# A change to a kernel

A Trainium2 kernel in raw Bass. Each change is traced through the code before it is run; then its result is given, and at the end why.

## The inputs

From the reference program:

~~~python
D_MODEL = 1024
BATCH = 1
SEQ = 256
DEPTH = 2
HEAD_DIM = 64
MIX_WIDTH = D_MODEL
DIFF_WIDTH = MIX_WIDTH // 2
DIFF_HEADS = DIFF_WIDTH // (2 * HEAD_DIM)
SWA_WIDTH = MIX_WIDTH - DIFF_WIDTH
SWA_Q_HEADS = SWA_WIDTH // HEAD_DIM
SWA_KV_HEADS = 2
SWA_GROUP = SWA_Q_HEADS // SWA_KV_HEADS
WINDOW = 128
BLOCK = 128
D_FF = ((8 * D_MODEL // 3 + 127) // 128) * 128
ROPE_THETA = 10000.0
ALPHA = (2.0 * DEPTH) ** 0.25
BETA = (8.0 * DEPTH) ** -0.25
LN_EPS = 1e-5
RMS_EPS = 1e-5
DQ = DIFF_HEADS * 2 * HEAD_DIM
DK = DIFF_HEADS * 2 * HEAD_DIM
DV = DIFF_HEADS * 2 * HEAD_DIM
SQ = SWA_Q_HEADS * HEAD_DIM
SK = SWA_KV_HEADS * HEAD_DIM
SV = SWA_KV_HEADS * HEAD_DIM
IN_COLS = DQ + DK + DV + SQ + SK + SV
CHUNK = 64
D_A = D_MODEL // 2
S5_H = 16
S5_G = D_A // S5_H
S5_P = 64
DT_MIN = 1e-3
DT_MAX = 1e-1
D_B = D_MODEL - D_A
POOL_WINDOWS = (2, 4, 8, 16)
POOL_GROUPS = len(POOL_WINDOWS)
POOL_C = D_B // POOL_GROUPS
SB_HEADS = 16
SB_HEAD_DIM = D_MODEL // SB_HEADS
TOP_K = 2
def setup_inputs(seed=0):
    out = dict(first_inputs(seed))
    for name, value in second_inputs(seed + 1).items():
        if name != "x":
            out[name + "_2"] = value
    return out
def setup_inputs(seed=0):
    import zlib
    import numpy as np
    out = dict(_drawn_inputs(seed))
    spreads = {}
    factors = {'swa_sink': 8.0,
     's5_lambda_re_2': 8.0,
     's5_b_im_2': 2.894,
     's5_c_re_2': 2.69,
     's5_c_im_2': 3.368,
     'ln_ffn_g_2': 3.963}
    for name, (base, spread) in spreads.items():
        noise = np.random.default_rng([zlib.crc32(name.encode()), seed]).standard_normal(out[name].shape)
        drawn = base * np.exp(spread * noise) if base else spread * noise
        out[name] = jnp.asarray(drawn.astype(out[name].dtype))
    for name, factor in factors.items():
        out[name] = (out[name] * factor).astype(out[name].dtype)
    return out
~~~

## The kernel

This version passes the check below. Parts that the changes do not touch are left out, as marked.

~~~python
import math
from contextlib import ExitStack, contextmanager
import numpy as np
import concourse.bass as bass
from concourse import mybir
ALU = mybir.AluOpType
ACT = mybir.ActivationFunctionType
F32 = mybir.dt.float32
F32R = mybir.dt.float32r
I32 = mybir.dt.int32
AX_X = mybir.AxisListType.X
P = 128
T = 256
TT = T // P
D = 1024
KD = D // P
DEPTH = 2
# ... lines 18 to 27 left out
HD = 64
# ... lines 29 to 33 left out
N_EXPERTS = 16
D_EXPERT = 512
EXPERT_STEPS = D_EXPERT // HALF
# ... lines 37 to 41 left out
S5_TILES = G5 * P5 // P
POOL_WINDOWS = (2, 4, 8, 16)
SLOTS = P
# ... lines 45 to 49 left out
TP_MID = float(np.float32(TWO_PI - TP_HI) * 1.0)
TP_MID = math.floor((TWO_PI - TP_HI) * 2.0 ** 21) / 2.0 ** 21
# ... lines 52 to 58 stand in the diff
    def __call__(self, sem, k=1):
# ... lines 60 to 66 left out
        before = dict(self.n)
# ... lines 68 to 81 left out
class FeedForward(Gated):
# ... lines 83 to 86 left out
    def gate_up(self, i, j, u):
        at = 2 * i + j
# ... lines 89 to 92 left out
    def down(self, i, j):
        at = 2 * i + j
# ... lines 95 to 99 left out
        ins = [w.rearrange("e (u k p) (j c) -> u j e p k c", p=P, u=2, c=HALF) for w in (w1, w3)]
# ... lines 101 to 103 left out
        e, half = i + j // EXPERT_STEPS, j % EXPERT_STEPS
# ... lines 105 to 111 left out
def program(nc, a, out):
    with ExitStack() as ctx:
# ... lines 114 to 117 left out
        def sem(name):
            return ctx.enter_context(nc.semaphore(name))
# ... lines 120 to 123 left out
        xt_hi = sb("xt_hi", [P, KD, T], F32R)
        xt_lo = sb("xt_lo", [P, KD, T], F32R)
# ... lines 126 to 135 left out
        cst = sb("cst", [P, C_END])
# ... lines 137 to 142 left out
        pool_w = sb("pool_w", [P, 4, P])
        rw_hi = sb("rw_hi", [P, KD, N_EXPERTS], F32R)
        rw_lo = sb("rw_lo", [P, KD, N_EXPERTS], F32R)
        before = sb("before", [P, N_EXPERTS, N_EXPERTS])
        half_pi = sb("half_pi", [P, 1])
        position = sb("position", [P, TT], I32)
        work = nc.alloc_sbuf_tensor_at("work", [P, 14336], F32, offset=WORK_AT)
        slot_mem = nc.alloc_sbuf_tensor_at("slot_mem", [P, 11744], F32R, offset=WORK_AT)
        overflow = sb("overflow", [P, 1], I32)
        y_bank = [[bank(f"y{t}{c}") for c in range(2)] for t in range(TT)]
        h_bank = [bank(f"h{t}") for t in range(TT)]
        turn_bank = [bank(f"turn{t}") for t in range(TT)]
# ... lines 155 to 158 left out
        const_loaded = sem("const_loaded")
        const_made = sem("const_made")
        gb_loaded = sem("gb_loaded")
        x_loaded = sem("x_loaded")
        first_half = sem("first_half")
# ... lines 164 to 173 left out
        xt_hi_ready = sem("xt_hi_ready")
        xt_lo_ready = sem("xt_lo_ready")
        tile_taken = sem("tile_taken")
        dve_link = sem("dve_link")
        act_link = sem("act_link")
        pool_link = sem("pool_link")
# ... lines 180 to 183 left out
        lam_sums = sem("lam_sums")
        lam_exps = sem("lam_exps")
        row_ready = sem("row_ready")
# ... lines 187 to 203 left out
        s5_loaded = sem("s5_loaded")
# ... lines 205 to 207 left out
        wide_turned = sem("wide_turned")
        wide_copied = sem("wide_copied")
        turns_ready = sem("turns_ready")
        trig_ready = sem("trig_ready")
        bu_ready = sem("bu_ready")
        scan_ready = sem("scan_ready")
# ... lines 214 to 219 stand in the diff
        routed = sem("routed")
# ... lines 221 to 227 left out
        all_half = [sem(f"all_half{l}") for l in range(DEPTH)]
        slots_ready = [sem(f"slots_ready{l}") for l in range(DEPTH)]
        gathered = [sem(f"gathered{l}") for l in range(DEPTH)]
        xe_ready = [sem(f"xe_ready{l}") for l in range(DEPTH)]
        first_gates = [sem(f"first_gates{l}") for l in range(DEPTH)]
        turn_taken = [sem(f"turn_taken{l}") for l in range(DEPTH)]
        last_out = [sem(f"last_out{l}") for l in range(DEPTH)]
        ye_hi_ready = [sem(f"ye_hi_ready{l}") for l in range(DEPTH)]
        ye_lo_ready = [sem(f"ye_lo_ready{l}") for l in range(DEPTH)]
        block = ctx.enter_context(nc.Block())
        ff = [[FeedForward(a["ffn1_w_in"][l], a["ffn1_w_out"][l]), FeedForward(a["ffn2_w_in"][l], a["ffn2_w_out"][l])]
# ... lines 239 to 243 left out
        def _(sp):
            seen = Tally(sp)
            n = [0]
            def load(*pieces):
                s = n[0] % RAW
                if n[0] >= RAW:
                    sp.wait_ge(lo_ready, seen(lo_ready))
                k = pieces[0].shape[1]
                dst = raw[s][:, :].rearrange("p (k c) -> p k c", k=k)
                c = UNIT // k // len(pieces)
                for q, src in enumerate(pieces):
                    sp.dma_start(dst[:, :, q * c:(q + 1) * c], src).then_inc(unit_loaded[s], 32 // len(pieces))
                n[0] += 1
# ... lines 257 to 298 left out
        def carve(tensor, at, *dims):
            n = int(np.prod(dims))
            v = tensor[:, at:at + n]
            if len(dims) == 1:
                return v
            names = "abcd"[:len(dims)]
# ... lines 305 to 311 stand in the diff
        kt1 = carve(work, 7680, 6, T)
# ... lines 313 to 327 left out
        ab_row = carve(work, 2048, TT, D)
# ... lines 329 to 335 stand in the diff
        n5 = carve(work, 12288, 2, 2, T)
        st5 = carve(work, 13312, 2, 2, T)
        b_nat = carve(work, 8192, 2, 16, 16)
        bb_wide = carve(work, 8704, 2, 16, 32)
# ... lines 340 to 346 stand in the diff
        sub_g = carve(params, 512, DEPTH, P)
        sink = carve(params, 768, DEPTH, SWA_Q)
        router_w = carve(params, 784, KD, N_EXPERTS)
        router_b = carve(params, 912, N_EXPERTS)
        lam_re, lam_im, log_dt = (carve(params, 928 + 16 * i, S5_TILES) for i in range(3))
        pool_scale = carve(params, 976, 4)
        d_skip = carve(params, 980, 4)
        N_LOADS = 14
        lam = carve(small, 0, DEPTH)
        lam_e = carve(small, 2, DEPTH, 2)
# ... lines 357 to 390 left out
        def _(pool):
            seen = Tally(pool)
            def link(ins):
                ins.then_inc(pool_link, 1)
                pool.wait_ge(pool_link, seen(pool_link))
            def load(dst, src, to=const_loaded):
                pool.dma_start(dst, src, allow_slow_non_contiguous=True).then_inc(to, 16)
# ... lines 398 to 444 left out
            for l in range(DEPTH):
# ... lines 446 to 453 left out
                if l == DEPTH - 1:
# ... lines 455 to 457 left out
                    pool.affine_select(out=tri_ones[:, 0:P], in_=tri_ones[:, 0:P], compare_op=ALU.not_equal,
                                       fill=-ELSEWHERE, base=0, pattern=[[-1, P]], channel_multiplier=1)\
                        .then_inc(const_made, 1)
# ... lines 461 to 466 stand in the diff
                else:
                    next_ln(a["ln_mix_g_2"][0], a["ln_mix_b_2"][0])
            def load_p(l):
                load(h[:, :, :], a["p_2"][l, 0].rearrange("(t p) c -> p t c", p=P), p_loaded)
            load_p(0)
            for i in range(S5_TILES):
                q, b = i % 4, i % 2
                pool.wait_ge(scan_ready, seen(scan_ready))
# ... lines 475 to 499 stand in the diff
# ... lines 500 to 510 left out
        def _(pe):
# ... lines 512 to 520 left out
            def tile(banks, parts=2, half=None):
                for u in range(parts):
                    w = unit(KD // parts)
                    width = UNIT // (KD // parts)
                    for t in range(TT):
                        for k in range(KD // parts):
                            mm = mm3(pe, banks[t][:, 0:width], xt_part(u * (KD // parts) + k, t), (w[0][:, k], w[1][:, k]),
                                     u == 0 and k == 0, u == parts - 1 and k == KD // parts - 1)
                        if t == 0 and u == parts - 1 and half is not None:
                            mm.then_inc(half, 1)
                    mm.then_inc(unit_used, 1)
# ... lines 532 to 556 left out
            def gated(w, half=first_half):
                def step(j):
                    tile(h_bank, half=half)
                    if j > 0:
                        down(j == 1, False)
                    turn_h()
                for j in range(w.peeled + 1):
                    step(j)
                with seen.loop(w.rounds, [(lo_ready, 6), (h_ready, 2 * TT), (ht_lo_ready, 2)]):
                    step(w.peeled + 1)
                    step(w.peeled + 2)
                n[0] += 6 * (w.rounds - 1)
                down(False, True)
# ... lines 570 to 583 left out
            def turn_rows(get, pairs, b0=0):
                for r in range(pairs):
                    b = (b0 + r) % 2
                    if r >= 2:
                        pe.wait_ge(col_ready, seen(col_ready))
                    for m in range(2):
                        for t in range(TT):
                            mm = pe.transpose(turn_bank[b][:, m * T + t * P:m * T + (t + 1) * P], get(2 * r + m, t),
                                              ident[:, :])
                    mm.then_inc(row_turned, 1)
                pe.wait_ge(col_ready, seen(col_ready, min(2, pairs)))
# ... lines 595 to 646 left out
            def stick_breaking():
# ... lines 648 to 669 left out
                def pv(i):
                    pe.wait_ge(pt_ready, seen(pt_ready))
                    pair, t = i // 2, i % 2
                    for c in range(2):
                        head = 2 * pair + c
                        at = (pair % 2) * T + t * P
                        for k in range(t + 1):
                            mm = pe.matmul(banks[pair // 2][HD * c:HD * c + HD, at:at + P],
# ... lines 678 to 681 left out
                pe.wait_ge(zm_ready, seen(zm_ready, 2))
# ... lines 683 to 690 stand in the diff
                    if r >= 2:
                        pe.wait_ge(wide_copied, seen(wide_copied))
                    for c in range(4):
# ... lines 694 to 696 left out
                            block = c_wide[:, r % 2, c, :]
# ... lines 698 to 705 stand in the diff
                        pe.wait_ge(scan_ready, seen(scan_ready))
                    for ri in range(2):
                        mm = pe.matmul(h_bank[i % 2][:, ri * T:(ri + 1) * T], bb_t[32 * q:32 * q + 32, ri, c, :],
                                       ab_t[32 * q:32 * q + 32, c, :], start=True, stop=True)
                    mm.then_inc(bu_ready, 1)
                def outputs(i):
                    c, q = i // 4, i % 4
                    pe.wait_ge(st_ready, seen(st_ready, 2))
                    for ri in range(2):
# ... lines 715 to 738 stand in the diff
                for t in range(TT):
# ... lines 740 to 766 left out
            def gathered_experts(l):
                turn, into_h, z = turn_bank[0], h_bank[0], (h_bank[1], turn_bank[1])
                def gather(q, b, dst):
                    for part in range(2):
                        for m in range(2):
                            at = (2 * part + m) * SLOTS
# ... lines 773 to 878 left out
        def _(act):
            seen = Tally(act)
            n = [0]
            def link(ins):
                ins.then_inc(act_link, 1)
                act.wait_ge(act_link, seen(act_link))
            def split(times=1):
                for _ in range(times):
                    s, r = n[0] % SPLIT, n[0] % RAW
                    act.wait_ge(unit_loaded[r], seen(unit_loaded[r], 32))
                    if n[0] >= SPLIT:
                        act.wait_ge(unit_used, seen(unit_used))
                    act.activation(hi[s][:, :], raw[r][:, :], ACT.Copy).then_inc(hi_ready, 1)
# ... lines 892 to 898 stand in the diff
                    split(1 if j == 0 else 2)
                    act.wait_ge(half, seen(half))
                    silu(0)
                    act.wait_ge(unit_used, seen.ahead(unit_used, 2 if j == 0 else 1))
                    silu(1)
                    split()
                    act.wait_ge(h_turned, seen(h_turned))
                    act.activation(ht_hi[:, :, :].rearrange("p k t -> p (k t)"), turn_bank[0][:, :], ACT.Copy)\
# ... lines 907 to 912 stand in the diff
                n[0] += 6 * (w.rounds - 1)
                if w is not moe[-1]:
                    split()
            def turned_to_xt():
                for t in range(TT):
                    for b in range(2):
                        act.wait_ge(x_turned, seen(x_turned))
                        act.activation(xt_hi[:, 4 * b:4 * b + 4, t * P:(t + 1) * P],
                                       turn_bank[b][:, :].rearrange("p (k t) -> p k t", k=4), ACT.Copy)\
                            .then_inc(xt_hi_ready, 1)
            def turned_rows(dsts):
                for r, dst in enumerate(dsts):
                    act.wait_ge(row_turned, seen(row_turned))
                    src = turn_bank[r % 2][:, :].rearrange("p (m t) -> p m t", m=2)
                    if len(dst.shape) == 3:
                        ins = act.activation(dst, src, ACT.Copy)
                    else:
                        for c in range(2):
# ... lines 931 to 937 stand in the diff
                act.wait_ge(act_link, seen(act_link))
                act.activation(rope[:, 0], rot[:, 0, 0:TT * HD].rearrange("p (t d) -> p t d", t=TT), ACT.Sin,
                               bias=half_pi[:, 0:1], scale=-1.0).then_inc(sines, 1)
            def hybrid(l):
                split(9)
                turned_rows([qz1[:, 0:2], qz1[:, 2:4], kt1[:, 0:2], kt1[:, 2:4], qz1[:, 4:6], qz1[:, 6:8], kt1[:, 4:6]])
                def exps(i):
                    b = i % 2
                    act.wait_ge(neg_ready, seen(neg_ready))
                    for c in range(2):
                        src = h_bank[b][:, c * T:(c + 1) * T] if i < 8 else e1[:, b, c]
# ... lines 949 to 953 left out
                def copies(i):
                    act.wait_ge(prob_turned, seen(prob_turned))
                    width = T if i < 8 else 2 * T
                    act.activation(pt1[:, i % 2, 0:width], turn_bank[i % 2][:, 0:width], ACT.Copy).then_inc(pt_ready, 1)
# ... lines 958 to 972 left out
            def stick_breaking():
                for j in range(6):
                    split(2)
                    if 1 <= j <= 4:
                        dst = (qz2, kt2)[(j - 1) // 2]
# ... lines 978 to 980 left out
                def logs(i):
# ... lines 982 to 986 left out
                    act.activation(v, v, ACT.Ln, bias=1.0).then_inc(sp_ready, 1)
                def weights(i):
                    b, n_keys = i % 2, (i % 2 + 1) * P
                    act.wait_ge(arg_ready, seen(arg_ready))
                    act.activation(w2[:, b, :, 0:n_keys], zm[:, b, :, 0:n_keys], ACT.Exp).then_inc(w_ready, 1)
                def copies(i):
                    act.wait_ge(prob_turned, seen(prob_turned))
                    for c in range(2):
                        at = slice(c * T, c * T + (i % 2 + 1) * P)
# ... lines 996 to 1005 left out
                for b in range(4):
                    act.activation(xt_hi[:, 2 * b:2 * b + 2, :],
# ... lines 1008 to 1016 stand in the diff
                act.wait_ge(s5_dve, seen(s5_dve))
# ... lines 1018 to 1038 stand in the diff
                act.activation(g5, g5, ACT.Sigmoid, scale=GELU_C).then_inc(s5_act, 1)
                act.wait_ge(s5_dve, seen(s5_dve))
                act.activation(xt_hi[:, 0:4, :], y5, ACT.Copy).then_inc(xt_hi_ready, 1)
                split()
                wait_units()
                for b in range(2):
                    act.activation(g5[:, 2 * b:2 * b + 2, :], h_bank[b][:, :].rearrange("p (m t) -> p m t", m=2),
# ... lines 1046 to 1056 stand in the diff
                    act.activation(rw_hi[:, :, :], router_w, ACT.Copy).then_inc(rw_hi_ready, 1)
# ... lines 1058 to 1060 left out
                for t in range(TT):
                    act.activation(xr[:, 0, t], x[:, t, :], ACT.Copy).then_inc(x_high, 1)
# ... lines 1063 to 1082 left out
            def gathered_experts(l):
# ... lines 1084 to 1091 left out
                def step(e, s, prev=True, next_=True):
# ... lines 1093 to 1104 left out
                    act.activation(ht_hi[:, :, 0:SLOTS], turn_bank[0][:, 0:2 * SLOTS].rearrange("p (k c) -> p k c", k=2),
                                   ACT.Copy).then_inc(ht_hi_ready, 1)
# ... lines 1107 to 1126 left out
                if l < DEPTH - 1:
# ... lines 1128 to 1144 stand in the diff
                turned_to_xt()
                before_experts(l)
                experts(l)
                if l < DEPTH - 1:
                    turned_to_xt()
        @block.vector
        def _(dve):
            seen = Tally(dve)
            n = [0]
            def link(ins):
                ins.then_inc(dve_link, 1)
                dve.wait_ge(dve_link, seen(dve_link))
            def split(times=1):
                for _ in range(times):
                    s, r = n[0] % SPLIT, n[0] % RAW
                    dve.wait_ge(hi_ready, seen(hi_ready))
                    dve.tensor_tensor(lo[s][:, :], raw[r][:, :], hi[s][:, :].bitcast(F32), ALU.subtract)\
                        .then_inc(lo_ready, 1)
                    n[0] += 1
            def wait_units():
                dve.wait_ge(unit_used, n[0] - AHEAD)
            def low_h():
                dve.wait_ge(ht_hi_ready, seen(ht_hi_ready))
# ... lines 1168 to 1174 stand in the diff
                        dve.wait_ge(gate_ready, seen(gate_ready))
                        up = h_bank[t][:, HALF:2 * HALF]
                        if w.experts:
                            e = i + j // EXPERT_STEPS
                            g = gates[:, t, e:e + 1] if isinstance(e, int) else gates[:, t, bass.ds(e, 1)]
                            ins = dve.scalar_tensor_tensor(out=h[:, t], in0=up, scalar=g, in1=gate_act[:, t],
                                                           op0=ALU.mult, op1=ALU.mult)
                        else:
                            ins = dve.tensor_tensor(h[:, t], up, gate_act[:, t], ALU.mult)
                        ins.then_inc(h_ready, 1)
                    split()
# ... lines 1186 to 1191 stand in the diff
                n[0] += 6 * (w.rounds - 1)
                if w is not moe[-1]:
                    split()
            def norm(k, coef, done, split_ahead=AHEAD):
                for t in range(TT):
# ... lines 1197 to 1200 left out
                    for c in range(2):
                        v = x[:, t, c * 512:(c + 1) * 512]
                        dve.scalar_tensor_tensor(out=v, in0=v, scalar=coef, in1=y_bank[t][c][:, :],
                                                 op0=ALU.mult, op1=ALU.add).then_inc(dve_link, 1)
# ... lines 1205 to 1216 left out
            def low_xt():
                for t in range(TT):
                    for b in range(2):
                        dve.wait_ge(xt_hi_ready, seen(xt_hi_ready))
                        at = (slice(None), slice(4 * b, 4 * b + 4), slice(t * P, (t + 1) * P))
# ... lines 1222 to 1229 left out
            def make_tables():
                dve.wait_ge(const_loaded, 16 * N_LOADS)
                prod = rot[:, 0, 0:DEPTH * 2 * HD].rearrange("p (l i d) -> p l i d", l=DEPTH, i=2)
                for l in range(DEPTH):
                    v = lam_in[:, l].rearrange("p (i j) d -> p j i d", j=2)
                    link(dve.tensor_tensor(prod[:, l], v[:, 0], v[:, 1], ALU.mult))
                dve.tensor_reduce(lam_e, prod, AX_X, ALU.add).then_inc(lam_sums, 1)
                dve.wait_ge(lam_exps, 1)
                for l in range(DEPTH):
                    link(dve.tensor_tensor(lam[:, l:l + 1], lam_e[:, l, 0:1], lam_e[:, l, 1:2], ALU.subtract))
                    link(dve.tensor_scalar(lam[:, l:l + 1], lam[:, l:l + 1], lambda_init(l), None, ALU.add))
                    link(dve.tensor_scalar(sub_g[:, l], sub_g[:, l], 1.0 - lambda_init(l), None, ALU.mult))
                link(dve.tensor_scalar(neg_sink, sink, -1.0, None, ALU.mult))
                pos = small[:, 52:54]
                link(dve.tensor_copy(pos, position[:, :]))
                ang = rot[:, 1, 0:TT * 32].rearrange("p (t f) -> p t f", t=TT)
                whole = rot[:, 1, 64:64 + TT * 32].rearrange("p (t f) -> p t f", t=TT)
                red = rot[:, 1, 128:128 + TT * 32].rearrange("p (t f) -> p t f", t=TT)
                for t in range(TT):
                    link(dve.tensor_scalar(ang[:, t], freq, pos[:, t:t + 1], None, ALU.mult))
                link(reduce_angle(red, ang, whole))
                link(dve.tensor_copy(rope[:, 0, :, 0:32], red))
                dve.tensor_copy(rope[:, 0, :, 32:64], red).then_inc(angles, 1)
                dve.wait_ge(sines, 1)
                link(dve.tensor_scalar(rope[:, 1, :, 0:32], rope[:, 1, :, 0:32], -1.0, None, ALU.mult))
# ... lines 1255 to 1335 left out
            def stick_breaking():
# ... lines 1337 to 1356 left out
                def exponents(i):
                    b, n_keys = i % 2, (i % 2 + 1) * P
                    dve.wait_ge(sp_ready, seen(sp_ready))
                    if i >= 2:
                        dve.wait_ge(prob_turned, 16 * DEPTH + i - 1)
# ... lines 1362 to 1364 left out
                    for c in range(2):
                        dve.tensor_tensor_scan(w2[:, b, c, 0:n_keys][:, ::-1], before[:, 1, 0:1].broadcast_to([P, n_keys]),
                                               soft[:, b, c, 0:n_keys][:, ::-1], 0.0, ALU.mult, ALU.add).then_inc(dve_link, 1)
                    dve.wait_ge(dve_link, seen(dve_link, 2))
                    dve.tensor_tensor(z, z, w2[:, b, :, 0:n_keys], ALU.subtract).then_inc(arg_ready, 1)
# ... lines 1370 to 1374 left out
                for b in range(4):
                    dve.wait_ge(xt_hi_ready, seen(xt_hi_ready))
                    dve.tensor_tensor(xt_lo[:, 2 * b:2 * b + 2, :],
# ... lines 1378 to 1385 stand in the diff
                reduce_angle(r5, ang5, k5).then_inc(s5_dve, 1)
# ... lines 1387 to 1390 left out
                link(dve.tensor_tensor(den, den, tmpb, ALU.add))
# ... lines 1392 to 1395 left out
                link(dve.tensor_scalar(lbr, lbr, 1.0, None, ALU.subtract))
                for f, (u, v), op in ((fre, (lam_re, lam_im), ALU.add), (fim, (lam_im, lam_re), ALU.subtract)):
                    link(dve.tensor_tensor(tmpa, lbr, u, ALU.mult))
                    link(dve.tensor_tensor(tmpb, lbi, v, ALU.mult))
# ... lines 1400 to 1406 stand in the diff
                for ri in range(2):
                    link(dve.tensor_tensor(bb_tmp[:, 0], b_nat[:, ri], f_re, ALU.mult))
                    link(dve.tensor_tensor(bb_tmp[:, 1], b_nat[:, 1 - ri], f_im, ALU.mult))
                    for g in range(2):
                        r = slice(P5 * g, P5 * g + P5)
                        link(dve.tensor_tensor(bb_wide[r, ri, :, 16 * g:16 * g + 16], bb_tmp[r, 0], bb_tmp[r, 1],
                                               ALU.subtract if ri == 0 else ALU.add))
                    for g in range(2):
# ... lines 1415 to 1434 stand in the diff
                        if i > 0:
# ... lines 1436 to 1442 stand in the diff
                        dve.tensor_tensor(m5[:, 0, 1], m5[:, 0, 1], m5[:, 1, 0], ALU.subtract).then_inc(dve_link, 1)
                        dve.wait_ge(dve_link, seen(dve_link, 2))
                        if i >= 2:
                            dve.wait_ge(st_ready, 2 * (i - 1))
                        for ri in range(2):
                            ins = dve.tensor_tensor_scan(s5[:, i % 2, ri], mag5[:, i:i + 1].broadcast_to([P, T]),
                                                         m5[:, 0, ri], 0.0, ALU.mult, ALU.add)
                        ins.then_inc(scan_ready, 1)
                dve.wait_ge(y_part, S5_TILES)
# ... lines 1452 to 1461 left out
                dve.wait_ge(xt_hi_ready, seen(xt_hi_ready))
                dve.tensor_tensor(xt_lo[:, 0:4, :], y5, xt_hi[:, 0:4, :].bitcast(F32), ALU.subtract).then_inc(xt_lo_ready, 1)
                split()
                dve.wait_ge(s5_act, seen(s5_act, 2))
# ... lines 1466 to 1477 stand in the diff
                    dve.wait_ge(rw_hi_ready, 1)
                    dve.tensor_tensor(rw_lo[:, :, :], router_w, rw_hi[:, :, :].bitcast(F32), ALU.subtract)\
                        .then_inc(rw_lo_ready, 1)
                split(1)
                if l == 0:
                    dve.wait_ge(const_made, 8)
# ... lines 1484 to 1487 left out
                bias = router_b.rearrange("p (o e) -> p o e", o=1).broadcast_to([P, TT, N_EXPERTS])
# ... lines 1489 to 1570 left out
            def gathered_experts(l):
# ... lines 1572 to 1618 left out
                if l < DEPTH - 1:
# ... lines 1620 to 1634 stand in the diff
                (s5_and_pool, stick_breaking)[l]()
# ... lines 1636 to 1646 left out
def constants():
# ... lines 1648 to 1658 stand in the diff
          "pool_scale_2", "ab_w_out_2", "sb_w_qkv_2", "sb_w_out_2", "ln_mix_g_2", "ln_mix_b_2", "ln_ffn_g_2",
          "ln_ffn_b_2", "router_w_2", "router_bias_2", "moe_w1_2", "moe_w3_2", "moe_w2_2", "ple_w_proj_2",
          "ple_w_gate_2"]
def kernel(**inputs):
# ... lines 1663 to 1671 stand in the diff
    program(nc, aps, out)
    r = run_bass_kernel_spmd(nc, [arrays], core_ids=[0])
    return r.results[0]["out"]
~~~

## The check

Each version is built for the chip and then run in the instruction-level simulator with its race detector on. The run must end, and the outputs must be finite and agree with the reference within bounds. A version can fail by a data race, a semaphore race, a deadlock, NaN or inf, wrong values, a read of memory that it has not written, or a refusal by the build. The simulator fills memory that was never written with NaN and refuses most reads of bytes that still belong to an earlier tile.

## Change 1, to the kernel above

~~~diff
--- before.py
+++ after.py
@@ -52,7 +52,7 @@
 TP_LO = TWO_PI - TP_HI - TP_MID
 GELU_C = 2.0 * math.sqrt(2.0 / math.pi)
 WORK_AT = 171968
-C_FREQ, C_TIME, C_COUNT, C_PAR, C_END = 0, 32, 288, 352, 354
+C_FREQ, C_TIME, C_PAR, C_END = 0, 32, 288, 290
 class Tally:
     def __init__(self, engine):
         self.engine, self.n, self.term = engine, {}, {}
@@ -214,6 +214,7 @@
         st_ready = sem("st_ready")
         y_part = sem("y_part")
         pooled = sem("pooled")
+        pooled_ready = sem("pooled_ready")
         pool_mixed = sem("pool_mixed")
         rw_hi_ready = sem("rw_hi_ready")
         rw_lo_ready = sem("rw_lo_ready")
@@ -305,7 +306,6 @@
             return v.rearrange(f"p ({' '.join(names)}) -> p {' '.join(names)}",
                                **{k: d for k, d in zip(names[1:], dims[1:])})
         freq, time_row = cst[:, C_FREQ:C_FREQ + 32], cst[:, C_TIME:C_TIME + T]
-        count_ratio = carve(cst, C_COUNT, 4, 16)
         parity = cst[:, C_PAR:C_PAR + 2]
         qk = carve(work, 0, TT, 1792)
         qz1 = carve(work, 3584, 8, 2, T)
@@ -329,7 +329,8 @@
         ab_t = carve(work, 0, 8, T)
         bb_t = carve(work, 4096, 2, 4, P)
         c_t = carve(work, 5120, 2, 4, P)
-        trig = carve(work, 6144, 2, 4, T)
+        trig = [carve(work, at, 2, 4, T) for at in (6144, 2048)]
+        pool_mat = carve(work, 12288, 4, TT, T)
         th = carve(work, 8192, 2, 4, T)
         m5 = carve(work, 10240, 2, 2, T)
         s5 = carve(work, 11264, 2, 2, T)
@@ -340,7 +341,6 @@
         c_nat = carve(work, 9728, 2, 4, P5)
         c_wide = carve(work, 10240, 2, 4, P)
         bb_tmp = carve(work, 11264, 2, 16, 16)
-        pool_pad = [carve(work, 6144 + 1088 * i, 4, 16 + T) for i in range(2)]
         y5 = carve(work, 8320, 4, T)
         g5 = carve(work, 9344, 4, T)
         lam_in = carve(params, 0, DEPTH, 4, HD)
@@ -461,6 +461,7 @@
                     for i, n in enumerate(("re", "im")):
                         load(b_nat[:, i], a[f"s5_b_{n}_2"][0].rearrange("(i g) p h -> (g p) i h", g=2), s5_loaded)
                         load(c_nat[:, i], a[f"s5_c_{n}_2"][0].rearrange("(c g) h p -> (g h) c p", c=4), s5_loaded)
+                    load(pool_mat, a["window_matrices"], s5_loaded)
                 ln_rstd(4 * LN_EPS)
                 if l < DEPTH - 1:
                     next_ln(a["ln_g"][l + 1, 0], a["ln_b"][l + 1, 0])
@@ -475,25 +476,13 @@
                 if i > 0:
                     pool.wait_ge(st_ready, 2 * i)
                 for j in range(2):
-                    pool.tensor_tensor(n5[:, j], s5[:, b], trig[:, j, q:q + 1, :].broadcast_to([P, 2, T]), ALU.mult)\
+                    pool.tensor_tensor(n5[:, j], s5[:, b], trig[i // 4 % 2][:, j, q:q + 1, :].broadcast_to([P, 2, T]), ALU.mult)\
                         .then_inc(pool_link, 1)
                 pool.wait_ge(pool_link, seen(pool_link, 2))
                 if i >= 2:
                     pool.wait_ge(y_part, seen(y_part))
                 pool.tensor_tensor(st5[:, b, 0], n5[:, 0, 0], n5[:, 1, 1], ALU.subtract).then_inc(st_ready, 1)
                 pool.tensor_tensor(st5[:, b, 1], n5[:, 0, 1], n5[:, 1, 0], ALU.add).then_inc(st_ready, 1)
-            for pad in pool_pad:
-                pool.memset(pad[:, :, 0:16], 0.0).then_inc(pool_link, 1)
-            pool.tensor_copy(pool_pad[0][:, :, 16:], ab_t[:, 4:8, :]).then_inc(pool_link, 1)
-            pool.wait_ge(pool_link, seen(pool_link, 3))
-            for g, w in enumerate(POOL_WINDOWS):
-                src, dst = pool_pad[g % 2], pool_pad[(g + 1) % 2]
-                link(pool.tensor_tensor(dst[:, g:4, 16:], src[:, g:4, 16:], src[:, g:4, 16 - w // 2:16 + T - w // 2], ALU.add))
-            for g, w in enumerate(POOL_WINDOWS):
-                s = pool_pad[(g + 1) % 2][:, g, 16:]
-                link(pool.tensor_tensor(s[:, 0:16], s[:, 0:16], count_ratio[:, g], ALU.mult))
-                link(pool.tensor_scalar(s, s, 1.0 / w, None, ALU.mult))
-                pool.tensor_tensor(s, s, ab_t[:, 4 + g], ALU.subtract).then_inc(pooled, 1)
             ln_rstd(LN_EPS)
             next_ln(a["ln_ffn_g_2"][0], a["ln_ffn_b_2"][0])
             ln_rstd(LN_EPS)
@@ -683,8 +672,6 @@
                 pe.wait_ge(xt_lo_ready, seen(xt_lo_ready, 4))
                 matrix()
             def s5_and_pool():
-                for j in range(2):
-                    tile([y_bank[t][j] for t in range(TT)])
                 pe.wait_ge(wide_ready, 4)
                 for r in range(4):
                     src = (bb_wide, c_wide)[r // 2]
@@ -698,8 +685,18 @@
                         mm = pe.transpose(turn_bank[r % 2][:, c * P:(c + 1) * P], block, ident[:, :])
                     mm.then_inc(wide_turned, 1)
                 pe.wait_ge(wide_copied, seen(wide_copied, 2))
-                pe.wait_ge(row_ready, seen(row_ready, 2 * TT))
-                turn_rows(lambda m, t: ab_row[:, t, m * P:(m + 1) * P], 4)
+                for j in range(2):
+                    tile([y_bank[t][j] for t in range(TT)])
+                pe.wait_ge(row_ready, seen(row_ready, TT))
+                turn_rows(lambda m, t: ab_row[:, t, m * P:(m + 1) * P], 2)
+                pe.wait_ge(row_ready, seen(row_ready, TT))
+                pe.wait_ge(s5_loaded, 16 * 5)
+                for g in range(4):
+                    for k in range(TT):
+                        mm = pe.matmul(y_bank[1][g // 2][:, (g % 2) * T:(g % 2 + 1) * T],
+                                       ab_row[:, k, (4 + g) * P:(5 + g) * P], pool_mat[:, g, k, :], start=k == 0,
+                                       stop=k == TT - 1)
+                mm.then_inc(pooled, 1)
                 def inputs(i):
                     c, q = i // 4, i % 4
                     if i >= 2:
@@ -715,24 +712,25 @@
                         mm = pe.matmul(y_bank[0][c // 2][32 * q:32 * q + 32, (c % 2) * T:(c % 2 + 1) * T],
                                        c_t[:, ri, c, 32 * q:32 * q + 32], st5[:, i % 2, ri], start=ri == 0, stop=ri == 1)
                     mm.then_inc(y_part, 1)
-                for i in range(S5_TILES + 1):
+                for i in range(S5_TILES + 2):
                     if i < S5_TILES:
                         inputs(i)
-                    if i > 0:
-                        outputs(i - 1)
-                for g in range(4):
-                    pe.wait_ge(pooled, seen(pooled))
-                    mm = pe.matmul(turn_bank[g // 2][:, (g % 2) * T:(g % 2 + 1) * T], pool_w[:, g, :],
-                                   pool_pad[(g + 1) % 2][:, g, 16:], start=True, stop=True)
-                mm.then_inc(pool_mixed, 1)
+                    if i >= 2:
+                        outputs(i - 2)
+                    if i == 1:
+                        pe.wait_ge(pooled_ready, 2)
+                        for g in range(4):
+                            mm = pe.matmul(turn_bank[g // 2][:, (g % 2) * T:(g % 2 + 1) * T], pool_w[:, g, :],
+                                           ab_t[:, 4 + g, :], start=True, stop=True)
+                        mm.then_inc(pool_mixed, 1)
                 w = unit(4)
-                pe.wait_ge(xt_lo_ready, seen(xt_lo_ready))
+                pe.wait_ge(xt_lo_ready, seen(xt_lo_ready, 2))
                 for m in range(4):
                     for k in range(4):
                         mm = mm3(pe, h_bank[m // 2][:, (m % 2) * T:(m % 2 + 1) * T],
                                  [v[:, k, m * P:(m + 1) * P] for v in w], (xt_hi[:, k, :], xt_lo[:, k, :]), k == 0, k == 3)
                 mm.then_inc(unit_used, 1)
-                pe.wait_ge(xt_lo_ready, seen(xt_lo_ready, 2))
+                pe.wait_ge(xt_lo_ready, seen(xt_lo_ready))
                 matrix()
             def before_experts():
                 pe.wait_ge(rw_lo_ready, 1)
@@ -892,7 +890,7 @@
                     n[0] += 1
             def wait_units():
                 act.wait_ge(unit_used, n[0] - AHEAD)
-            def gated(w, half=first_half):
+            def gated(w, half=first_half, aside=None):
                 def silu(t):
                     act.activation(gate_act[:, t], h_bank[t][:, 0:HALF], ACT.Silu).then_inc(gate_ready, 1)
                 def step(j):
@@ -907,6 +905,8 @@
                         .then_inc(ht_hi_ready, 1)
                 for j in range(w.peeled + 1):
                     step(j)
+                    if j == 1 and aside is not None:
+                        aside()
                 with seen.loop(w.rounds, [(s, 32) for s in unit_loaded] + [(unit_used, 6), (half, 2), (h_turned, 2)]):
                     step(1)
                     step(1)
@@ -931,7 +931,11 @@
                             rows = slice(HD * c, HD * c + HD)
                             ins = act.activation(dst[rows, :, c], src[rows], ACT.Copy)
                     ins.then_inc(col_ready, 1)
-            def make_rope():
+            def make_tables():
+                act.wait_ge(const_loaded, 16 * N_LOADS)
+                act.wait_ge(const_made, 7)
+                act.wait_ge(lam_sums, 1)
+                act.activation(lam_e, lam_e, ACT.Exp).then_inc(lam_exps, 1)
                 act.wait_ge(angles, seen(angles))
                 act.activation(rope[:, 1], rope[:, 0], ACT.Sin).then_inc(act_link, 1)
                 link(act.activation(rot[:, 0, 0:TT * HD].rearrange("p (t d) -> p t d", t=TT), rope[:, 0], ACT.Abs))
@@ -1008,9 +1012,7 @@
                                    y_bank[b // 2][b % 2][:, :].rearrange("p (k t) -> p k t", k=2), ACT.Copy)\
                         .then_inc(xt_hi_ready, 1)
                 split(4)
-            def s5_and_pool():
-                split(4)
-                act.wait_ge(s5_loaded, 16 * 4)
+            def s5_parameters():
                 act.activation(dt5, log_dt, ACT.Exp).then_inc(s5_act, 1)
                 act.wait_ge(s5_dve, seen(s5_dve))
                 act.activation(mag5, tmpa, ACT.Exp).then_inc(s5_act, 1)
@@ -1018,21 +1020,37 @@
                 act.activation(sin5, r5, ACT.Sin).then_inc(s5_act, 1)
                 link(act.activation(abs5, r5, ACT.Abs))
                 act.activation(cos5, abs5, ACT.Sin, bias=half_pi[:, 0:1], scale=-1.0).then_inc(s5_act, 1)
+            def s5_and_pool():
                 for r in range(4):
                     act.wait_ge(wide_turned, seen(wide_turned))
                     dst = (bb_t, c_t)[r // 2][:, r % 2]
                     act.activation(dst, turn_bank[r % 2][:, :].rearrange("p (c m) -> p c m", c=4), ACT.Copy,
                                    scale=-1.0 if r == 3 else 1.0).then_inc(wide_copied, 1)
-                turned_rows([ab_t[:, 2 * r:2 * r + 2, :] for r in range(4)])
-                for c in range(4):
+                def sines_of(c):
                     act.wait_ge(turns_ready, seen(turns_ready))
-                    if c > 0:
-                        act.wait_ge(st_ready, 8 * c)
-                    act.activation(trig[:, 1], th[:, 0], ACT.Sin, scale=6.283185).then_inc(act_link, 1)
+                    if c >= 2:
+                        act.wait_ge(st_ready, 8 * (c - 1))
+                    act.activation(trig[c % 2][:, 1], th[:, 0], ACT.Sin, scale=6.283185).then_inc(act_link, 1)
                     link(act.activation(th[:, 1], th[:, 0], ACT.Abs))
                     act.wait_ge(act_link, seen(act_link))
-                    act.activation(trig[:, 0], th[:, 1], ACT.Sin, bias=half_pi[:, 0:1], scale=-6.283185)\
+                    act.activation(trig[c % 2][:, 0], th[:, 1], ACT.Sin, bias=half_pi[:, 0:1], scale=-6.283185)\
                         .then_inc(trig_ready, 1)
+                split(2)
+                sines_of(0)
+                split(2)
+                turned_rows([ab_t[:, 2 * r:2 * r + 2, :] for r in range(2)])
+                act.wait_ge(pooled, 1)
+                for b in range(2):
+                    act.activation(ab_t[:, 4 + 2 * b:6 + 2 * b, :], y_bank[1][b][:, :].rearrange("p (g t) -> p g t", g=2),
+                                   ACT.Copy).then_inc(pooled_ready, 1)
+                sines_of(1)
+                act.wait_ge(pool_mixed, 1)
+                for g in range(4):
+                    ins = act.activation(xt_hi[:, 4 + g, :], turn_bank[g // 2][:, (g % 2) * T:(g % 2 + 1) * T], ACT.Copy,
+                                         scale=pool_scale[:, g:g + 1])
+                ins.then_inc(xt_hi_ready, 1)
+                for c in range(2, 4):
+                    sines_of(c)
                 act.wait_ge(s5_dve, seen(s5_dve))
                 act.activation(g5, y5, ACT.Square).then_inc(s5_act, 1)
                 act.wait_ge(s5_dve, seen(s5_dve))
@@ -1046,11 +1064,6 @@
                                    ACT.Sigmoid).then_inc(s5_act, 1)
                 act.wait_ge(s5_dve, seen(s5_dve))
                 act.activation(xt_hi[:, 0:4, :], y5, ACT.Copy).then_inc(xt_hi_ready, 1)
-                act.wait_ge(pool_mixed, 1)
-                for g in range(4):
-                    ins = act.activation(xt_hi[:, 4 + g, :], turn_bank[g // 2][:, (g % 2) * T:(g % 2 + 1) * T], ACT.Copy,
-                                         scale=pool_scale[:, g:g + 1])
-                ins.then_inc(xt_hi_ready, 1)
                 split(4)
             def before_experts(l):
                 if l == 0:
@@ -1128,17 +1141,12 @@
                     split()
             split(AHEAD)
             turned_to_xt()
-            act.wait_ge(const_loaded, 16 * N_LOADS)
-            act.wait_ge(const_made, 7)
-            act.wait_ge(lam_sums, 1)
-            act.activation(lam_e, lam_e, ACT.Exp).then_inc(lam_exps, 1)
-            make_rope()
             for l in range(DEPTH):
-                gated(ff[l][0])
+                gated(ff[l][0], aside=make_tables if l == 0 else None)
                 turned_to_xt()
                 hybrid(l)
                 turned_to_xt()
-                gated(ff[l][1])
+                gated(ff[l][1], aside=s5_parameters if l == DEPTH - 1 else None)
                 turned_to_xt()
             for l in range(DEPTH):
                 (s5_and_pool, stick_breaking)[l]()
@@ -1168,7 +1176,7 @@
                 dve.tensor_tensor(ht_lo[:, :, :].rearrange("p k t -> p (k t)"), turn_bank[0][:, :],
                                   ht_hi[:, :, :].bitcast(F32).rearrange("p k t -> p (k t)"), ALU.subtract)\
                     .then_inc(ht_lo_ready, 1)
-            def gated(w):
+            def gated(w, aside=None):
                 def step(i, j):
                     split(1 if j == 0 else 2)
                     for t in range(TT):
@@ -1186,6 +1194,8 @@
                     low_h()
                 for j in range(w.peeled + 1):
                     step(0, j)
+                    if j == 1 and aside is not None:
+                        aside()
                 with seen.loop(w.rounds, [(hi_ready, 6), (gate_ready, 2 * TT), (ht_hi_ready, 2)]) as i:
                     step(i, w.peeled + 1)
                     step(i, w.peeled + 2)
@@ -1378,8 +1388,7 @@
                                       y_bank[b // 2][b % 2][:, :].rearrange("p (k t) -> p k t", k=2),
                                       xt_hi[:, 2 * b:2 * b + 2, :].bitcast(F32), ALU.subtract).then_inc(xt_lo_ready, 1)
                 split(4)
-            def s5_and_pool():
-                split(4)
+            def s5_parameters():
                 dve.wait_ge(s5_act, seen(s5_act))
                 link(dve.tensor_tensor(ang5, lam_im, dt5, ALU.mult))
                 dve.tensor_tensor(tmpa, lam_re, dt5, ALU.mult).then_inc(s5_dve, 1)
@@ -1400,7 +1409,7 @@
                     first, second = (tmpa, tmpb) if op is ALU.add else (tmpb, tmpa)
                     link(dve.tensor_tensor(f, first, second, op))
                     link(dve.tensor_tensor(f, f, den, ALU.mult))
-                dve.wait_ge(s5_loaded, 16 * 4)
+                dve.wait_ge(s5_loaded, 16 * 5)
                 link(dve.memset(bb_wide, 0.0))
                 f_re = fre.rearrange("p (i o) -> p i o", o=1).broadcast_to([P, 16, 16])
                 f_im = fim.rearrange("p (i o) -> p i o", o=1).broadcast_to([P, 16, 16])
@@ -1415,20 +1424,32 @@
                         ins = dve.tensor_scalar(c_wide[:, ri, :, P5 * g:P5 * g + P5], c_nat[:, ri], parity[:, g:g + 1],
                                                 None, ALU.mult)
                         ins.then_inc(wide_ready, 1)
-                wait_units()
-                for j in range(2):
-                    for t in range(TT):
-                        dve.tensor_copy(ab_row[:, t, j * 512:(j + 1) * 512], y_bank[t][j][:, :]).then_inc(row_ready, 1)
-                dve.wait_ge(wide_turned, 4)
-                for c in range(4):
-                    if c > 0:
-                        dve.wait_ge(trig_ready, c)
+            def s5_and_pool():
+                def angles_of(c):
                     phi = phi5[:, 4 * c:4 * c + 4].rearrange("p (i o) -> p i o", o=1).broadcast_to([P, 4, T])
                     time = time_row.rearrange("p (o t) -> p o t", o=1).broadcast_to([P, 4, T])
                     link(dve.tensor_tensor(th[:, 0], phi, time, ALU.mult))
                     link(dve.tensor_scalar(th[:, 1], th[:, 0], ROUND, ROUND, ALU.add, ALU.subtract))
                     dve.tensor_tensor(th[:, 0], th[:, 0], th[:, 1], ALU.subtract).then_inc(turns_ready, 1)
+                dve.wait_ge(wide_turned, 4)
+                angles_of(0)
+                for j in range(2):
+                    split(2)
+                    wait_units()
+                    for t in range(TT):
+                        dve.tensor_copy(ab_row[:, t, j * 512:(j + 1) * 512], y_bank[t][j][:, :]).then_inc(row_ready, 1)
+                for c in range(4):
                     dve.wait_ge(trig_ready, c + 1)
+                    if c < 3:
+                        angles_of(c + 1)
+                    if c == 1:
+                        dve.wait_ge(xt_hi_ready, seen(xt_hi_ready))
+                        for g in range(4):
+                            ins = dve.scalar_tensor_tensor(out=xt_lo[:, 4 + g, :],
+                                                           in0=turn_bank[g // 2][:, (g % 2) * T:(g % 2 + 1) * T],
+                                                           scalar=pool_scale[:, g:g + 1], in1=xt_hi[:, 4 + g, :].bitcast(F32),
+                                                           op0=ALU.mult, op1=ALU.subtract)
+                        ins.then_inc(xt_lo_ready, 1)
                     for q in range(4):
                         i = 4 * c + q
                         dve.wait_ge(bu_ready, seen(bu_ready))
@@ -1436,7 +1457,7 @@
                             dve.wait_ge(scan_ready, i)
                         bu = h_bank[i % 2][:, :].rearrange("p (c t) -> p c t", c=2)
                         for j in range(2):
-                            dve.tensor_tensor(m5[:, j], bu, trig[:, j, q:q + 1, :].broadcast_to([P, 2, T]), ALU.mult)\
+                            dve.tensor_tensor(m5[:, j], bu, trig[c % 2][:, j, q:q + 1, :].broadcast_to([P, 2, T]), ALU.mult)\
                                 .then_inc(dve_link, 1)
                         dve.wait_ge(dve_link, seen(dve_link, 2))
                         dve.tensor_tensor(m5[:, 0, 0], m5[:, 0, 0], m5[:, 1, 1], ALU.add).then_inc(dve_link, 1)
@@ -1466,12 +1487,6 @@
                 dve.tensor_tensor(y5, y5, g5, ALU.mult).then_inc(s5_dve, 1)
                 dve.wait_ge(xt_hi_ready, seen(xt_hi_ready))
                 dve.tensor_tensor(xt_lo[:, 0:4, :], y5, xt_hi[:, 0:4, :].bitcast(F32), ALU.subtract).then_inc(xt_lo_ready, 1)
-                dve.wait_ge(xt_hi_ready, seen(xt_hi_ready))
-                for g in range(4):
-                    ins = dve.scalar_tensor_tensor(out=xt_lo[:, 4 + g, :], in0=turn_bank[g // 2][:, (g % 2) * T:(g % 2 + 1) * T],
-                                                   scalar=pool_scale[:, g:g + 1], in1=xt_hi[:, 4 + g, :].bitcast(F32),
-                                                   op0=ALU.mult, op1=ALU.subtract)
-                ins.then_inc(xt_lo_ready, 1)
                 split(4)
             def before_experts(l):
                 if l == 0:
@@ -1620,15 +1635,14 @@
                     split()
             split(AHEAD)
             low_xt()
-            make_tables()
             for l in range(DEPTH):
-                gated(ff[l][0])
+                gated(ff[l][0], aside=make_tables if l == 0 else None)
                 norm(3 * l, 2 * ALPHA, x_ready)
                 low_xt()
                 hybrid(l)
                 norm(3 * l + 1, ALPHA, x_ready)
                 low_xt()
-                gated(ff[l][1])
+                gated(ff[l][1], aside=s5_parameters if l == DEPTH - 1 else None)
                 norm(3 * l + 2, 2 * ALPHA, x_ready)
                 low_xt()
             for l in range(DEPTH):
@@ -1648,11 +1662,14 @@
     c = np.zeros((P, C_END), np.float32)
     c[:, C_FREQ:C_FREQ + 32] = np.power(np.float32(10000.0), -np.arange(0, HD, 2, dtype=np.float32) / np.float32(HD))
     c[:, C_TIME:C_TIME + T] = np.arange(T)
-    for g, w in enumerate(POOL_WINDOWS):
-        c[:, C_COUNT + 16 * g:C_COUNT + 16 * g + 16] = w / np.minimum(np.arange(16) + 1, w).astype(np.float32)
     for g in range(2):
         c[:, C_PAR + g] = (np.arange(P) // H5) % 2 == g
     return c
+def window_matrices():
+    token, time = np.arange(T)[:, None], np.arange(T)[None, :]
+    m = [((token <= time) & (token > time - w)) / np.minimum(time + 1, w).astype(np.float32) - (token == time)
+         for w in POOL_WINDOWS]
+    return np.stack(m).astype(np.float32).reshape(len(POOL_WINDOWS), TT, P, T).transpose(2, 0, 1, 3)
 _NAMES = ["x", "positions", "w_in", "w_out", "diff_lambda", "diff_subln_g", "swa_sink", "ffn1_w_in", "ffn1_w_out",
           "ffn2_w_in", "ffn2_w_out", "ln_g", "ln_b", "p_2", "ab_w_in_2", "s5_lambda_re_2", "s5_lambda_im_2",
           "s5_log_dt_2", "s5_b_re_2", "s5_b_im_2", "s5_c_re_2", "s5_c_im_2", "s5_d_2", "s5_w_glu_2", "pool_w_2",
@@ -1663,9 +1680,9 @@
     import concourse.bacc as bacc
     from concourse.bass_utils import run_bass_kernel_spmd
     nc = bacc.Bacc("TRN2", target_bir_lowering=False, num_devices=1)
-    inputs = {**inputs, "constants": constants()}
+    inputs = {**inputs, "constants": constants(), "window_matrices": window_matrices()}
     arrays, aps = {}, {}
-    for name in _NAMES + ["constants"]:
+    for name in _NAMES + ["constants", "window_matrices"]:
         arrays[name] = np.ascontiguousarray(inputs[name])
         aps[name] = nc.dram_tensor(name, arrays[name].shape, mybir.dt.from_np(arrays[name].dtype), kind="ExternalInput").ap()
     out = nc.dram_tensor("out", (1, T, D), F32, kind="ExternalOutput").ap()
~~~

### Trace

**1. The hunks in order.**
- Constants: `C_COUNT` and `count_ratio` go; `cst` shrinks from 354 to 290 columns.
- One new semaphore, `pooled_ready`.
- `trig` becomes two buffers at work 6144 and 2048, and `pool_mat` is placed at 12288. `pool_pad` goes.
- Pool queue: a fifth `s5_loaded` DMA, `trig[i // 4 % 2]` in the loop, and the window sums removed.
- PE: the wide transposes precede the two tiles, there are two turned pairs instead of four, window matmuls go into `y_bank[1]`, outputs lag by two, and the mix sits at `i == 1`.
- ACT and DVE: `make_tables` and `s5_parameters` become `aside` calls inside `gated`. `s5_and_pool` is reordered, and the pool half of `xt` comes first.
- Host: `window_matrices` is added.

**2. Columns of `cst`.** Frequency takes 0..31, time 32..287, parity 288..289, and the end is 290. `constants()` fills each of these. The only printed uses of `count_ratio` are removed with it.

**3. Work map, in fp32 columns.**

| Buffer | Range |
|---|---|
| `ab_t` | 0..2047 |
| `ab_row`, `trig[1]` | 2048..4095 |
| `bb_t` | 4096..5119 |
| `c_t` | 5120..6143 |
| `trig[0]` | 6144..8191 |
| `th` | 8192..10239 |
| `m5` | 10240..11263 |
| `s5` | 11264..12287 |
| `n5` | 12288..13311 |
| `st5` | 13312..14335 |
| `pool_mat` | 12288..14335 |

`work` has 14336 columns, so nothing leaves it. Three sharings need an order: `trig[1]` with `ab_row`, `pool_mat` with `n5` and `st5`, and `th` with the wide inputs.

**4. Does `n5` overwrite `pool_mat` too early?** Pool's first `n5` write waits for `scan_ready` 1. That scan follows `bu_ready` 1, carried by a matmul of `inputs(0)`, which PE issues after the eight window matmuls. The Trainium skill's TensorE page says MATMULs start and complete in program order, so the reads are over by then.

**5. Is `pool_mat` present when PE reads it?** `s5_loaded` receives b and c for re and im, four loads, plus this one: 80. PE has `pe.wait_ge(s5_loaded, 16 * 5)`, and DVE also waits for 80. The host array is (4,2,128,256) transposed to (128,4,2,256), which is the carve's shape. Whether hybrid data still occupies 12288 upward when the DMA is issued depends on left-out waits before this branch. The neighbouring loads into 8192 upward are issued at the same place.

**6. `trig[1]` over `ab_row`.** The first write is `sines_of(1)`, after `act.wait_ge(pooled, 1)`. `pooled` is raised by the last window matmul, the last reader of `ab_row`; the two transposed pairs came earlier. This sharing is ordered.

**7. Reuse of `trig`.** `sines_of(2)` refills buffer 0 after `st_ready` 8, meaning Pool has finished tiles 0..3 and DVE has scanned them. `sines_of(3)` refills buffer 1 after 16, tiles 4..7. At i=5 Pool picks 5//4%2=1 and DVE picks c=1. `th` is refilled only after `trig_ready` c+1, the last ACT read of the previous angles.

**8. `th` over `b_nat`, `bb_wide` and `c_nat`.** `angles_of(0)` follows `dve.wait_ge(wide_turned, 4)`, so PE has read both wide arrays. Those arrays were completed by DVE (`wide_ready` 4) after `b_nat` and `c_nat` were consumed.

**9. Units.** Each tile takes two. DVE does `split(2)` and `wait_units()`, so the first threshold is start+2, the end of tile 0, and the second is start+4. ACT splits 2, then 2. The `sines_of(0)` between them needs only `turns_ready`, which DVE supplies before any split. No cycle appears.

**10. PSUM.** Row copies raise `row_ready` j-major: two counts cover columns 0..511, which the two pairs transpose, and two more cover the rest. Window matmuls write `y_bank[1]` only after all four copies. The two groups in one bank run one after the other, so a clear by `start` cannot damage an open sum. `outputs` uses `y_bank[0]` while ACT reads `y_bank[1]`, different banks.

The mix writes `turn_bank` after `turn_rows` has waited for both `col_ready` counts. ACT then reads the banks, and DVE reads them after `xt_hi_ready`.

**11. Do the early wide transposes meet a reader of `turn_bank`?** They now run before the tiles, while `low_xt` reads the same banks. The tiles need `xt_lo`, so an `xt_lo_ready` wait must stand before them. Printed callers wait outside `tile`, as in `pe.wait_ge(xt_lo_ready, seen(xt_lo_ready, 4))` before `matrix()`. The exact line for this entry is left out.

**12. Pipeline depth two.** Range 18: i=0 and 1 give only inputs; i=2 gives `inputs(2)` then `outputs(0)`; i=17 gives `outputs(15)`. Pool tile 2 waits for `y_part` 1, which needs `st_ready` 2 and `scan_ready` 1, both already possible. Middle trip 8: `inputs(8)` needs scan 7, `outputs(6)` needs `st_ready` 14, and Pool tile 8 needs `y_part` 7. Each looks backwards. DVE ends at `y_part` 16.

At `i == 1` the mix waits for `pooled_ready` 2. ACT reaches those copies after `sines_of(0)` and the two pairs, before needing any `st_ready`.

**13. Operand order of the pool half.** ACT raises `xt_hi_ready` for the pool half, then for GELU, then for the gated result, and DVE subtracts in that order. PE takes two `xt_lo_ready` counts before the GLU matmuls and one before `matrix()`: three increments, three counts. Are old `xt` readers gone? `pooled` and `unit_used` place the writes after both tiles.

**14. Does the `aside` run, and can it block?** D_FF is 2816, eleven steps of 256, and loop trips are pairs, so `peeled` is even. `down(j == 1, False)` inside the loop would restart sums on every trip if `peeled` were 0, so it is at least 2 and j=1 occurs. Both engines reach it after the same step. ACT waits for `lam_sums` and `angles`, DVE for `lam_exps` and `sines`; each is produced before the partner's next wait.

The `s5_act` and `s5_dve` exchange keeps its order. DVE's wait for `s5_loaded` depends on Pool DMAs issued before `ln_rstd(4 * LN_EPS)`, hence before this feed-forward's norm.

**15. Survival of the parameters.** `mag5` and `phi5` must now live through the norm after the feed-forward. Their carves are left out, so an overlap with norm scratch can be neither shown nor excluded.

**16. Values.** Each matrix column holds 1/min(t+1,w) over the window, minus the identity. That is the removed sum, scale and subtraction. The product lhsT.T @ rhs gives channel by time, as `pool_w` expects.

**17. Weighing.** No printed line gives a fault. The riskiest new access is `pool_mat` beneath `n5` and `st5`, closed by PE order through `bu_ready` to `scan_ready`. What remains open is whether hybrid data still occupies 12288 upward when the DMA is issued, the unseen `turn_bank` entry wait and the unseen parameter carves. The forecast is a pass; if it failed, a race would be the likeliest form.

Verdict before the run: it passes the check (chance of passing: 77 in 100).

### Result

The version passed the check.

## Why change 1 passed

A near version failed with a semaphore race:

~~~text
SemaphoreRace: DVE (I-11526) waits for semaphore $154 s5_loaded >= 64, which can be met by Pool (I-898) (incremented it to 16), Pool (I-899) (incremented it to 32), Pool (I-900) (incremented it to 48), Pool (I-901) (incremented it to 64) and also by Pool (I-899) (incremented it to 32), Pool (I-900) (incremented it to 48), Pool (I-901) (incremented it to 64), Pool (I-902) (incremented it to 80): on hardware the wait may pass after either.
~~~

From that version to this one:

~~~diff
--- before.py
+++ after.py
@@ -1410,5 +1410,5 @@
                     link(dve.tensor_tensor(f, first, second, op))
                     link(dve.tensor_tensor(f, f, den, ALU.mult))
-                dve.wait_ge(s5_loaded, 16 * 4)
+                dve.wait_ge(s5_loaded, 16 * 5)
                 link(dve.memset(bb_wide, 0.0))
                 f_re = fre.rearrange("p (i o) -> p i o", o=1).broadcast_to([P, 16, 16])
~~~

The change adds a fifth DMA on a semaphore already waited on: `load(pool_mat, a["window_matrices"], s5_loaded)` joins the two `b_nat` and two `c_nat` loads, each worth 16, so the full count becomes 80. DVE's wait before it touches `b_nat` and `c_nat` had to grow with it, and `dve.wait_ge(s5_loaded, 16 * 5)` does that; ACT's old wait at 64 is removed, and PE's new one is also 80.

The near version kept `16 * 4` in that DVE line. Its message says 64 can be met by Pool I-898 to I-901, or by I-899 to I-902, which by issue order are likely the four b and c loads, and the last three of them plus the matrix load. In the second case the first load may still be in flight while DVE multiplies `b_nat`. The DMA page gives the same rule: DMAs sharing a semaphore complete in no fixed order, and only the full count says that all data landed. At 80 no subset suffices.

The other risk, `pool_mat` under `n5` and `st5`, is ordered by PE's in-order matmuls, `bu_ready` and `scan_ready`.

The trace in hindsight. The forecast was right. Step 5 decided it: five loads make 80, and both waits ask for 80; it did not spell out that 64 could be met without a b or c load, which is the near version's fault. Step 14 reads "D_FF is 2816, eleven steps of 256": 8*1024//3 is 2730, rounded up to 2816, and 2816/256 is 11, though HALF's definition is left out. Its claim that `peeled` is even and at least 2 is inferred from the printed loops; the definition of `peeled` is left out. Steps 5, 11 and 15 left doubts on unprinted lines: hybrid data under the DMA, the `turn_bank` entry wait, the parameter carves. The pass settles these for the simulator's check; on a chip, not run. Two statements are inexact, without effect on the verdict. Step 3 counts three sharings that need an order, but `m5` also lies over `c_wide`, which PE reads; `dve.wait_ge(wide_turned, 4)` orders that one too. Step 10 has `outputs` run while ACT reads `y_bank[1]`, but PE waits for `pooled_ready` 2 at `i == 1`, so those reads are over before `outputs(0)`.

To carry over. When a DMA is added to a semaphore that other loads share, recount every wait on it: a wait below the new full total can be met by the wrong subset of loads, unless each load it does not count is ordered after the wait or after the loads it counts.
